# A change to a kernel

A Trainium2 kernel in Tile for eight cores. Each change is traced through the code before it is run; then its result is given, and at the end why.

## The inputs

From the reference program:

~~~python
D_MODEL = 1024
BATCH = 1
SEQ = 512
DEPTH = 2
CTX_LEN = 256
GRID_W = 64
HEAD_DIM = 64
D_MIX = D_MODEL
NA_HEADS = D_MIX // (4 * HEAD_DIM)
NA_WIDTH = NA_HEADS * HEAD_DIM
CONV_CH = D_MIX // 4
WA_HEADS = D_MIX // (2 * HEAD_DIM)
WA_KV_HEADS = WA_HEADS // 4
WA_QW = WA_HEADS * HEAD_DIM
WA_KVW = WA_KV_HEADS * HEAD_DIM
NA_WIN_ROWS = 8
NA_WIN_COLS = 16
CONV_WIDTH = 3
WA_WINDOW = 128
WA_BLOCK = 128
FFN_DIM = 4 * D_MODEL
ROPE_BASE = 10000.0
EPS = 1e-6
NEG_INF = -1e30
IN_SPLITS = (NA_WIDTH, NA_WIDTH, NA_WIDTH, CONV_CH, CONV_CH, CONV_CH, WA_QW, WA_KVW, WA_KVW)
IN_OFF = tuple(int(v) for v in np.cumsum((0,) + IN_SPLITS))
IN_WIDTH = IN_OFF[-1]
kernel_name = "hymba_natten_shortconv_swa_prefix_dit"
_drawn_inputs = setup_float32
def setup_float32(seed: int = 0) -> dict:
    key = jax.random.key(0)
    ks = jax.random.split(key, 21)
    f32 = jnp.float32
    def nrm(k, shape, s):
        return jax.random.normal(k, shape, f32) * s
    return {
        "x": nrm(ks[0], (BATCH, SEQ, D_MODEL), 1.0),
        "c": nrm(ks[1], (BATCH, D_MODEL), 1.0),
        "ctx": nrm(ks[2], (BATCH, CTX_LEN, D_MODEL), 1.0),
        "c_ctx": nrm(ks[3], (D_MODEL,), 1.0),
        "w_mod": nrm(ks[4], (DEPTH, D_MODEL, 6 * D_MODEL), 0.5 * D_MODEL ** -0.5),
        "b_mod": nrm(ks[5], (DEPTH, 6 * D_MODEL), 0.02),
        "g_norm1": 1.0 + nrm(ks[6], (DEPTH, D_MODEL), 0.02),
        "g_norm2": 1.0 + nrm(ks[7], (DEPTH, D_MODEL), 0.02),
        "w_in": nrm(ks[8], (DEPTH, D_MODEL, IN_WIDTH), D_MODEL ** -0.5),
        "na_q_gain": 1.0 + nrm(ks[9], (DEPTH, HEAD_DIM), 0.02),
        "na_k_gain": 1.0 + nrm(ks[10], (DEPTH, HEAD_DIM), 0.02),
        "na_rpb": nrm(ks[11], (DEPTH, NA_HEADS, 2 * NA_WIN_ROWS - 1, 2 * NA_WIN_COLS - 1), 0.1),
        "conv_w": nrm(ks[12], (DEPTH, CONV_WIDTH, CONV_CH), CONV_WIDTH ** -0.5),
        "conv_bias": nrm(ks[13], (DEPTH, CONV_CH), 0.02),
        "wa_q_gain": 1.0 + nrm(ks[14], (DEPTH, HEAD_DIM), 0.02),
        "wa_k_gain": 1.0 + nrm(ks[15], (DEPTH, HEAD_DIM), 0.02),
        "wa_sink": nrm(ks[16], (DEPTH, WA_HEADS), 0.5),
        "g_out": 1.0 + nrm(ks[17], (DEPTH, D_MIX), 0.02),
        "w_o": nrm(ks[18], (DEPTH, D_MIX, D_MODEL), D_MIX ** -0.5),
        "w_fc1": nrm(ks[19], (DEPTH, D_MODEL, FFN_DIM), D_MODEL ** -0.5),
        "w_fc2": nrm(ks[20], (DEPTH, FFN_DIM, D_MODEL), FFN_DIM ** -0.5),
    }
def setup_float32(seed=0):
    import zlib
    import numpy as np
    out = dict(_drawn_inputs(seed))
    spreads = {}
    factors = {'g_norm1': 6.416,
     'g_norm2': 4.627,
     'na_q_gain': 8.0,
     'na_k_gain': 8.0,
     'na_rpb': 8.0,
     'conv_bias': 64.0,
     'wa_q_gain': 8.0,
     'wa_k_gain': 8.0,
     'wa_sink': 8.0,
     'g_out': 6.621}
    for name, (base, spread) in spreads.items():
        noise = np.random.default_rng([zlib.crc32(name.encode()), seed]).standard_normal(out[name].shape)
        drawn = base * np.exp(spread * noise) if base else spread * noise
        out[name] = __import__('jax').numpy.asarray(drawn.astype(out[name].dtype))
    for name, factor in factors.items():
        out[name] = (out[name] * factor).astype(out[name].dtype)
    return out
def setup_inputs():
    return {k: jnp.asarray(v).astype(jnp.bfloat16) for k, v in setup_float32(0).items()}
~~~

## The kernel

This version passes the check below. Parts that the changes do not touch are left out, as marked.

~~~python
import numpy as np
import ml_dtypes
import concourse.bass as bass
from concourse import mybir
A = mybir.AluOpType
AF = mybir.ActivationFunctionType
BF = mybir.dt.bfloat16
F32 = mybir.dt.float32
HF = mybir.dt.float16
FR = mybir.dt.float32r
ALL = ("core_a", "core_b", "hbm")
J4 = ("core_a", "core_b")
# ... lines 13 to 15 left out
T0 = 32
# ... lines 17 to 33 left out
def _tables():
    d = np.arange(64)
    inv = 10000.0 ** (-(np.arange(16) / 16.0))
# ... lines 37 to 68 left out
    sel = np.zeros((24, 2, 3, 128), np.float32)
# ... lines 70 to 76 left out
    return rope, sq, wm, nm, eh, sel, ind
def run(g):
    for _ in g:
        pass
def chain(*gs):
    for g in gs:
        yield from g
def pipe(gs):
    live = []
    gs = list(gs)
    while gs or live:
        if gs:
            live.insert(0, gs.pop(0))
        for g in list(live):
            try:
                next(g)
# ... lines 93 to 98 stand in the diff
    def __iter__(self):
        return self
    def __next__(self):
        return next(self.g)
def weave(main, fill, every, drain=True):
    n = 0
    for _ in main:
        n += 1
        if n % every == 0:
            next(fill, None)
        yield
    if drain:
        yield from fill
def kernel(tc, ins, outs):
# ... lines 113 to 116 left out
    hf = lambda a: np.ascontiguousarray(a).astype(np.float16)
    cn = np.zeros((128, 584), np.uint16)
    cn[:, 0:384] = hf(sq_np.reshape(128, 384)).view(np.uint16)
    cn[:, 384:390] = bf(ind_np.reshape(128, 6)).view(np.uint16)
    cn[:, 390:454] = bf(nm_np).view(np.uint16)
    cn[0:31, 454:582] = bf(eh_np).view(np.uint16)
    off = np.zeros((128, 2), np.float32)
    off[0, 1] = off[1, 0] = -30000.0
    cn[:, 582:584] = bf(off).view(np.uint16)
    cn_d = nc.inline_tensor(cn.view(ml_dtypes.bfloat16), "c_small")
    rope_d = nc.inline_tensor(hf(rope_np), "c_rope")
# ... lines 128 to 134 stand in the diff
    t128 = nc.tensor.snap(p_t * 128)
    t256 = nc.tensor.snap(p_t * 256)
    from contextlib import ExitStack
    with ExitStack() as es:
        W = es.enter_context(tc.sbuf_pool(name="weights", bufs=1))
        C = es.enter_context(tc.sbuf_pool(name="consts", bufs=1))
        K = es.enter_context(tc.sbuf_pool(name="keep", bufs=1))
        T = es.enter_context(tc.sbuf_pool(name="tmp", bufs=2))
        PS = es.enter_context(tc.psum_pool(name="ps", bufs=1))
        def b1(name="b1"):
            return PS.tile([128, 512], F32, name=name, tag="b1", bufs=4)
        def b2(name="b2"):
            return PS.tile([128, 1024], F32, name=name, tag="b2", bufs=2)
        ET = mybir.EngineType
        es.enter_context(tc.manual_schedule(engines={ET.PE, ET.SP, ET.Pool}))
        dma = nc.sync.dma_start
        nc.scalar.preload_act_table_set("natural_log_exp_and_others")
        cs = C.tile([128, 584], BF, name="cs")
        xin = T.tile([128, 6, 128], BF, name="xin", tag="P", bufs=2)
        v1 = C.tile([16, 128], BF, name="v1")
        v2 = C.tile([20, 128], BF, name="v2")
        nc.gpsimd.memset(v2[:], 0.0)
        adma = nc.scalar.dma_start
        dma(out=xin[:, 2:6], in_=ins["x"][0].rearrange("(t p) c -> p t c", p=128))
        dma(out=xin[:, 0:2], in_=ins["ctx"][0].rearrange("(t p) c -> p t c", p=128))
        adma(out=cs[:], in_=cn_d[:, :])
        v0 = C.tile([2, 128], BF, name="v0")
        dma(out=v0[0:1], in_=ins["c"][:, :])
        dma(out=v0[1:2], in_=ins["c_ctx"].rearrange("(o p) -> o p", o=1))
        sqc = cs[:, 0:384].bitcast(HF).rearrange("p (a c) -> p a c", a=3)
        ind = cs[:, 384:390].rearrange("p (a c) -> p a c", a=2)
        nm = cs[:, 390:454]
        eh = cs[0:31, 454:582]
        wmod = [W.tile([128, 6, 8, 128], BF, name="wmod", tag="wmod") for l in range(2)]
        def load_mod(l, m0, m1):
            dma(out=wmod[l][:, m0:m1].rearrange("p m r c -> p (m r c)"), in_=ins["w_mod"][l][:, 1024 * m0:1024 * m1])
        def fence(ap):
# ... lines 172 to 180 stand in the diff
        w2 = [W.tile([128, 4, 1024], BF, name=f"w2{l}") for l in range(2)]
        def load_win(l, part):
            src = ins["w_in"][l].rearrange("(k p) c -> p k c", p=128)
            na = lambda b, dst: dma(out=win[l][:, :, dst], in_=src[:, :, bass.ds(j_s * 64 + 256 * b, 64)])
            if part == 0:
                dma(out=win[l][:, :, 0], in_=src[:, :, bass.ds(g_s * 64 + 2048, 64)])
                na(1, 1)
                na(2, 2)
                dma(out=win[l][:, :, 3], in_=src[:, :, bass.ds(g_s * 64 + 2176, 64)])
            else:
                dma(out=win[l][:, :, 4:6].rearrange("p k a c -> p k (a c)"), in_=src[:, :, bass.ds(j_s * 128 + 1536, 128)])
                na(4, 6)
                na(0, 7)
                na(5, 8)
                na(3, 9)
        def load_wo(l):
            s = ins["w_o"][l]
            dma(out=wo[l][:, :, 0], in_=s[512:1024].rearrange("(j p) c -> p j c", p=128))
            dma(out=wo[l][64:128, :, 1], in_=s[0:256].rearrange("(j p) c -> p j c", p=64))
            dma(out=wo[l][0:64, :, 1], in_=s[256:512].rearrange("(j p) c -> p j c", p=64))
        def load_ffn(l):
            dma(out=w1[l][:], in_=ins["w_fc1"][l].rearrange("(k p) c -> p k c", p=128))
            dma(out=w2[l][:], in_=ins["w_fc2"][l].rearrange("(k p) c -> p k c", p=128))
# ... lines 204 to 219 stand in the diff
        dma(out=v2[2:4, 0:64], in_=ins["g_out"][:, bass.ds(j_s * 64 + 256, 64)])
        rk = C.tile([128, 2, 512], HF, name="rk")
        rq = C.tile([128, 2, 256], HF, name="rq")
        wm = C.tile([128, 2, 640], BF, name="wm")
        sink_b = C.tile([128, 4], BF, name="sink_b")
        sel_f = T.tile([24, 6, 128], F32, name="sel_f", tag="ms", bufs=2)
        ident, rot, hmean = sqc[:, 0, :], sqc[:, 1, :], sqc[:, 2, :]
        identb = C.tile([128, 128], BF, name="identb")
# ... lines 228 to 231 left out
        hmean = C.tile([128, 128], BF, name="hmeanb")
        nc.vector.tensor_copy(hmean[:], sqc[:, 2, :])
        eps_t = C.tile([128, 1], F32, name="eps_t")
        nc.vector.memset(eps_t[:], EPS)
# ... lines 236 to 241 left out
            pt = PS.tile([128, 512], F32, name="b1", tag="b1", bufs=4)
# ... lines 243 to 247 left out
        hx = [K.tile([128, 8, 576], HF, name="hx")] * 2
        ox = [K.tile([128, 8, 512], BF, name="ox")] * 2
# ... lines 250 to 257 left out
        s2gb = [K.tile([128, 8, 2], HF, name=f"s2g{l}") for l in range(2)]
# ... lines 259 to 261 left out
        def gather(dst, src, pattern):
            recv = next(sems)
            kw = {"rearrange": pattern} if "S" in pattern.split("->")[0] else {"repeat": pattern}
            inc = cc.remote_dma_broadcast_einops(dst, src, remote_sem=recv, **kw)
            cc.wait_inc(recv, inc, acquire=[dst])
        def send_stats(chunks, sg):
            n = len(chunks)
            st = T.tile([1, 256], FR, name="st") if n == 1 else T.tile([1, 768], FR, name="st3", tag="ms", bufs=2)
            for i, c in enumerate(chunks):
                sq = T.tile([128, 256], BF, name="sq", tag="sq")
                nc.scalar.activation(sq[:], xT[c][:], AF.Square)
                ps = b1()
                nc.tensor.matmul(ps[0:1, 0:256], lhsT=ones[:], rhs=sq[:], start=True, stop=True)
                nc.vector.tensor_copy(st[:, i * 256:(i + 1) * 256], ps[0:1, 0:256])
            gather(sg, st[:, 0:256 * n], "R p f -> S (R p) f")
            return sg
# ... lines 278 to 291 stand in the diff
        pv = b1()
        pvb = pv[:].bitcast(BF)
        nc.tensor.transpose(pvb[:, 0:2], v0[:], identb[0:2, 0:2])
        cT = C.tile([128, 2], F32, name="cT")
        nc.vector.tensor_copy(cT[:], pvb[:, 0:2])
        cm = C.tile([128, 2], F32, name="cm")
        nc.vector.tensor_scalar(cm[:], cT[:], -80.0, None, A.max)
        nc.scalar.activation(cm[:], cm[:], AF.Exp, scale=-1.0)
        nc.vector.tensor_scalar(cm[:], cm[:], 1.0, None, A.add)
        nc.vector.reciprocal(cm[:], cm[:])
        silu = C.tile([128, 2], HF, name="silu")
        nc.vector.tensor_tensor(silu[:], cm[:], cT[:], A.mult)
        pv = b1()
        pvb = pv[:].bitcast(BF)
        nc.tensor.transpose(pvb[:, 0:16], v1[:], identb[0:16, 0:16])
        vT1 = C.tile([128, 16], F32, name="vT1")
        nc.vector.tensor_copy(vT1[:], pvb[:, 0:16])
        mod = [C.tile([128, 6, 2], F32, name=f"mod{l}") for l in range(2)]
        amp = [C.tile([128, 2, 2], F32, name=f"amp{l}") for l in range(2)]
        def modulate(l, lo, hi):
            n = hi - lo
            ps = b1()
# ... lines 314 to 317 left out
            mp = T.tile([128, 8, 12], F32, name="mp", bufs=1)
            nc.vector.tensor_copy(mp[:, :, 0:2 * n], ps[:, 0:16 * n].rearrange("p (r f) -> p r f", r=8))
            mg = mgb[n]
            gather(mg[:], mp[:, :, 0:2 * n], "R p S f -> S p R f")
            sm = T.tile([128, 6, 2], F32, name="msum")
            nc.vector.tensor_reduce(sm[:, 0:n].rearrange("p m c -> p (m c)"), mg[:].rearrange("p r f -> p f r"), axis=mybir.AxisListType.X, op=A.add)
            nc.vector.tensor_tensor(mod[l][:, lo:hi], sm[:, 0:n], vT1[:, 6 * l + lo:6 * l + hi].unsqueeze(2).to_broadcast([128, n, 2]), A.add)
# ... lines 325 to 330 stand in the diff
            t = T.tile([128, 256], F32, name="hpre", tag="rt1")
            k = cond(c)
            nc.vector.scalar_tensor_tensor(t[:], xT[c][:], amp[l][:, 0, k:k + 1], rs[:], A.mult, A.mult)
            h = T.tile([128, 256], HF, name="hown", bufs=3)
            nc.vector.tensor_scalar(h[:], t[:], mod[l][:, 0, k:k + 1], None, A.add)
            return h
        sg0 = send_stats([1, 2, 0], sgh[:])
        modulate(0, 0, 2)
# ... lines 339 to 345 stand in the diff
            nc.gpsimd.memset(hx[l][:, :, T0 - 1:T0], 0.0)
            nc.gpsimd.memset(hx[l][:, :, T0 + 512:T0 + 513], 0.0)
        def send_h1(l, c, rs):
            h = make_h(l, c, rs)
            dst = hc[l][:, :, T0:T0 + 256] if c == 0 else hx[l][:, :, T0 + 256 * (c - 1):T0 + 256 * c]
            gather(dst, h[:], "R p f -> S p R f")
# ... lines 352 to 357 stand in the diff
        dma(out=sink_b[:], in_=ins["wa_sink"].rearrange("l h -> (l h)").partition_broadcast(128))
        fence(hc[0][0:1, 0, T0:T0 + 1])
        dma(out=sel_f[:], in_=sel_d[:, :, :, :].rearrange("r a g c -> r (a g) c"))
        load_mod(0, 2, 6)
        load_wo(0)
        load_ffn(0)
        pv2 = b1()
        pv2b = pv2[:].bitcast(BF)
        nc.tensor.transpose(pv2b[:, 0:20], v2[:], identb[0:20, 0:20])
        vT2 = C.tile([128, 20], F32, name="vT2")
        nc.vector.tensor_copy(vT2[:], pv2b[:, 0:20])
        nc.vector.tensor_scalar(vT2[:, 4:6], vT2[:, 4:6], 0.125, None, A.mult)
        nc.vector.tensor_scalar(vT2[:, 8:10], vT2[:, 8:10], 0.125, None, A.mult)
        nbias = C.tile([128, 2, 2, 768], BF, name="nbias")
        prp = b1()
        prpb = prp[:].bitcast(BF)
# ... lines 374 to 393 left out
        kTc = [K.tile([128, 256], HF, name="kTc")] * 2
        kTx = [K.tile([128, 512], HF, name="kTx")] * 2
        vc = [K.tile([128, 2, 128], HF, name="vc")] * 2
        vx = [K.tile([128, 4, 128], HF, name="vx")] * 2
        def blk(l, k, t):
            return win[l][:, k, 2 * t:2 * t + 2].rearrange("p a c -> p (a c)")
        def proj(l, t, rhs_of, n):
            ps = b1()
            for k in range(8):
                nc.tensor.matmul(ps[:, 0:n], lhsT=blk(l, k, t), rhs=rhs_of(k), start=(k == 0), stop=(k == 7))
            return ps
        def head_sq(ps, n, p0=0):
            sq = T.tile([128, 256], BF, name="sqh")
            nc.scalar.activation(sq[p0:128, 0:n], ps[p0:128, 0:n], AF.Square)
            return sq
        def head_norm(sq, n, p0=0):
# ... lines 410 to 416 stand in the diff
        def scaled(dst, ps, gain, r, n, p0=0):
            nc.vector.scalar_tensor_tensor(dst, ps[p0:128, 0:n], gain, r[p0:128, 0:n], A.mult, A.mult)
        def rope(qn, tab, dsts):
            pr = b1()
            nc.tensor.matmul(pr[:, 0:256], lhsT=rot, rhs=qn[:], start=True, stop=True)
            t1 = T.tile([128, 256], F32, name="rt1", tag="rt1")
            nc.vector.tensor_tensor(t1[:], qn[:], tab[:, 0], A.mult)
            t2 = T.tile([128, 256], F32, name="rt2", bufs=1)
            nc.vector.tensor_tensor(t2[:], pr[:, 0:256], tab[:, 1], A.mult)
            for dst, p0, pn in dsts:
                nc.vector.tensor_tensor(dst, t1[p0:p0 + pn], t2[p0:p0 + pn], A.add)
        def kgen(l, c):
            h, base = (hc[l], T0) if c == 0 else (hx[l], T0 + 256 * (c - 1))
            ps = proj(l, 0, lambda k: h[:, k, base:base + 256], 256)
            sq = head_sq(ps, 256)
            yield
            r = head_norm(sq, 256)
            gain = vT2[:, 6 + l:7 + l]
            if c == 0:
                scaled(kTc[l][:], ps, gain, r, 256)
            else:
                qn = T.tile([128, 256], HF, name="qn")
                scaled(qn[:], ps, gain, r, 256)
                yield
                yield
                rope(qn, rk[:, :, 256 * (c - 1):256 * c], [(kTx[l][:, 256 * (c - 1):256 * c], 0, 128)])
        def vgen(l, c):
            h, base = (hc[l], T0) if c == 0 else (hx[l], T0 + 256 * (c - 1))
            pv_ = b1()
            for t in range(2):
                for k in range(8):
                    nc.tensor.matmul(pv_[:, 128 * t:128 * t + 128], lhsT=h[:, k, base + 128 * t:base + 128 * t + 128], rhs=blk(l, k, 1), start=(k == 0), stop=(k == 7))
            dst = vc[l][:, 0:2] if c == 0 else vx[l][:, 2 * (c - 1):2 * c]
            nc.scalar.copy(dst, pv_[:, 0:256].rearrange("p (t c) -> p t c", t=2))
            yield
        def qargs(l, is_x):
            return (256, hx[l], t256) if is_x else (128, hc[l], t128)
        def qwgen(l, is_x, res):
            n, h, off = qargs(l, is_x)
            qw = T.tile([64, 2, 256], HF, name="qw")
            res["qw"] = qw
            ps = proj(l, 2, lambda k: h[:, k, bass.ds(off + T0, n)], n)
            sq = head_sq(ps, n)
            yield
            r = head_norm(sq, n)
            gain = vT2[:, 4 + l:5 + l]
            if is_x:
                qn = T.tile([128, 256], HF, name="qn")
                scaled(qn[:], ps, gain, r, 256)
                yield
                yield
                rope(qn, rq, [(qw[:, 0, :], 0, 64), (qw[:, 1, :], 64, 64)])
            else:
                for hh in range(2):
                    s = slice(64 * hh, 64 * hh + 64)
                    nc.vector.scalar_tensor_tensor(qw[:, hh, 0:n], ps[s, 0:n], gain[s], r[s, 0:n], A.mult, A.mult)
        def qngen(l, is_x, res):
            n, h, off = qargs(l, is_x)
            ps4 = proj(l, 3, lambda k: h[:, k, bass.ds(off + T0, n)], n)
            sq = head_sq(ps4, n, 64)
            cb = T.tile([64, 256], F32, name="cb", tag="wb_", bufs=1)
            nc.scalar.copy(cb[:, 0:n], ps4[0:64, 0:n])
            res["cb"] = cb
            yield
            r4 = head_norm(sq, n, 64)
            qn = T.tile([128, 256], HF, name="qna")
            res["qn"] = qn
            scaled(qn[64:128, 0:n], ps4, vT2[64:128, 8 + l:9 + l], r4, n, 64)
        def convgen(l, is_x, res):
            n, h, off = qargs(l, is_x)
            ps5 = proj(l, 4, lambda k: h[:, k, bass.ds(off + (T0 - 1), n + 2)], n + 2)
            cx = T.tile([128, 258], F32, name="cx", bufs=1)
            hi = slice(0, 64)
            nc.scalar.copy(cx[hi, 0:n + 2], ps5[64:128, 0:n + 2])
            u = T.tile([128, 258], F32, name="cu", bufs=1)
            nc.vector.tensor_tensor(u[hi, 0:n + 2], ps5[hi, 0:n + 2], cx[hi, 0:n + 2], A.mult)
            y = T.tile([128, 256], F32, name="cy", bufs=1)
            cw = lambda t: vT2[hi, 10 + 3 * l + t:11 + 3 * l + t]
            nc.vector.tensor_scalar(y[hi, 0:n], u[hi, 0:n], cw(0), vT2[hi, 16 + l:17 + l], A.mult, A.add)
# ... lines 496 to 502 stand in the diff
            nc.vector.tensor_scalar(op[hi, n:2 * n], y[hi, 0:n], vT2[hi, 2 + l:3 + l], None, A.mult)
            yield
        def softmax_block(S, nk, mask, sink_ap):
            ms = T.tile([128, 776], F32, name="ms", tag="ms", bufs=2)
            m = T.tile([128, 1], F32, name="m", bufs=4)
            nc.vector.tensor_tensor_reduce(out=ms[:, 0:nk], in0=S[:, 0:nk], in1=mask, scale=1.0,
                                           scalar=sink_ap if sink_ap is not None else -3.0e38, op0=A.add, op1=A.max, accum_out=m[:])
            n = nk
            if sink_ap is not None:
                nc.vector.tensor_copy(ms[:, nk:nk + 1], sink_ap)
                n = nk + 1
            nm_ = T.tile([128, 1], F32, name="negm", bufs=4)
            nc.vector.tensor_scalar(nm_[:], m[:], -1.0, None, A.mult)
            P = T.tile([128, 776], HF, name="P", tag="P", bufs=2)
            s = T.tile([128, 1], F32, name="ssum", bufs=4)
            nc.scalar.activation(P[:, 0:n], ms[:, 0:n], AF.Exp, bias=nm_[:], accum_out=s[:])
            rc = T.tile([128, 1], F32, name="rcp", bufs=4)
# ... lines 520 to 528 left out
        def attention(l, is_x, res):
            ni = 2 if is_x else 1
            nq = 128 * ni
            kW = 5 if is_x else 2
            kN = 6 if is_x else 2
            qw, qn, op, sqo = res["qw"], res["qn"], res["op"], res["sq"]
            ptw = T.tile([128, 5, 2, 256], HF, name="ptw", tag="ptw", bufs=1)
            ptn = T.tile([128, 6, 256], HF, name="ptn", bufs=1)
            wr, nr = slice(0, 64), slice(64, 128)
            def na(i):
                S = b2()
                lq = qn[nr, 128 * i:128 * i + 128]
                nc.tensor.matmul(S[:, 0:256], lhsT=lq, rhs=kTc[l][nr, :], start=True, stop=True)
                if is_x:
                    nc.tensor.matmul(S[:, 256:512], lhsT=lq, rhs=kTx[l][nr, 0:256], start=True, stop=True)
                    nc.tensor.matmul(S[:, 512:768], lhsT=lq, rhs=kTx[l][nr, 256:512], start=True, stop=True)
                P = softmax_block(S, 128 * kN, nbias[:, l, i, 0:128 * kN], None)
                yield
                yield
                pt = transposed(P, 128 * kN)
                nc.vector.tensor_copy(ptn[:, 0:kN, 128 * i:128 * i + 128], pt)
            def wa(h, i):
                S = b2()
                lq = qw[:, h, 128 * i:128 * i + 128]
                nc.tensor.matmul(S[:, 0:256], lhsT=lq, rhs=kTc[l][wr, :], start=True, stop=True)
                if is_x:
                    nc.tensor.matmul(S[:, 256:512], lhsT=lq, rhs=kTx[l][wr, bass.ds(t128, 256)], start=True, stop=True)
                    nc.tensor.matmul(S[:, 512:640], lhsT=lq, rhs=kTx[l][wr, bass.ds(t128 + 256, 128)], start=True, stop=True)
                P = softmax_block(S, 128 * kW, wm[:, i, 0:128 * kW], sink[:, 2 * l + h:2 * l + h + 1])
                yield
# ... lines 559 to 584 stand in the diff
            dst = ox[l] if is_x else oc
            ps = b1()
            for t in range(2):
                nc.tensor.matmul(ps[0:3, 0:n], lhsT=ind[:, t], rhs=res["sq"][:, t, 0:n], start=(t == 0), stop=(t == 1))
            gather(dst[:], res["op"][:, 0:2 * n], "R p f -> S p R f")
            st = T.tile([3, 256], FR, name="sto", tag="sto", bufs=1)
            nc.vector.tensor_copy(st[:, 0:n], ps[0:3, 0:n])
# ... lines 592 to 607 stand in the diff
            pn = b1("pno")
            for hf in (c - 1,) if c else (0, 1):
                n = 256 if c else 128
                o = 0 if c else 128 * hf
                src = ox[l] if c else oc
                rw, rc_ = slice(64, 128), slice(0, 64)
                for j in range(4):
                    nc.tensor.matmul(pw[:, o:o + n], lhsT=wo[l][:, j, 0], rhs=src[:, 2 * j + hf, 0:n], start=(j == 0), stop=(j == 3))
                for j in range(4):
                    nc.tensor.matmul(pn[:, o:o + n], lhsT=wo[l][rw, j, 1], rhs=src[rw, 2 * j + hf, n:2 * n], start=(j == 0), stop=(j == 3))
                    nc.tensor.matmul(pw[:, 512 + o:512 + o + n], lhsT=wo[l][rc_, j, 1], rhs=src[rc_, 2 * j + hf, n:2 * n], start=(j == 0), stop=(j == 3))
# ... lines 619 to 629 stand in the diff
            yield from send_z(l, c)
        h2, rs2, inv = {}, {}, {}
        def send_z(l, c):
            k = cond(c)
            z = T.tile([128, 256], BF, name="z", tag="z")
            nc.vector.tensor_scalar(z[:], xT[c][:], amp[l][:, 1, k:k + 1], None, A.mult)
            h2[l, c] = h2b[c]
            gather(h2[l, c][:], z[:], "R p f -> S p R f")
            sg = send_stats([c], sgzb[c][:])
            sgz[c] = sg
            yield
            r = log_ms(sg, 0)
            inv[l, c] = T.tile([128, 256], BF, name="inv")
            nc.scalar.activation(inv[l, c][:], r[:], AF.Exp, scale=0.5, bias=offs[:, k:k + 1])
            rs2[l, c] = T.tile([128, 256], F32, name="rs2", bufs=3)
            nc.scalar.activation(rs2[l, c][:], r[:], AF.Exp, scale=-1.0)
        b1r = [C.tile([128, 512], HF, name=f"b1r{l}") for l in range(2)]
# ... lines 647 to 656 stand in the diff
            nc.vector.tensor_copy(b1r[l][0:2], ps[0:2, :])
        ya = {}
        def ffn(l, c):
            hh = h2[l, c]
            hm = T.tile([128, 4, 256], BF, name="hm", bufs=1)
            ps = b2()
            for m in range(4):
                for k in range(8):
                    nc.tensor.matmul(ps[:, 256 * m:256 * m + 256], lhsT=w1[l][:, k, 128 * m:128 * m + 128], rhs=hh[:, k], start=(k == 0), stop=False)
                nc.tensor.matmul(ps[:, 256 * m:256 * m + 256], lhsT=b1r[l][:, 128 * m:128 * m + 128], rhs=inv[l, c][:], start=False, stop=True)
                if m % 2 == 0:
                    yield
                else:
                    rl = T.tile([128, 512], BF, name="rl", bufs=1)
                    nc.scalar.activation(rl[:], ps[:, 256 * (m - 1):256 * (m + 1)], AF.Relu)
                    nc.vector.scalar_tensor_tensor(hm[:, m - 1:m + 1].rearrange("p a b -> p (a b)"), ps[:, 256 * (m - 1):256 * (m + 1)], 0.0, rl[:], A.max, A.mult)
                    yield
# ... lines 674 to 689 left out
        def ffn_out(l, c):
            if l == 1:
                xt = T.tile([128, 2, 128], BF, name="xt", tag="sq")
                for t in range(2):
                    ps = b1()
                    for r in range(8):
                        nc.tensor.matmul(ps[:, 0:128], lhsT=ya[l, c][:, r, 128 * t:128 * t + 128], rhs=dgt[:], start=(r == 0), stop=(r == 7))
                    nc.vector.scalar_tensor_tensor(xt[:, t], ps[:, 0:128], rcol[c][:, t:t + 1], xtok[c][:, t], A.mult, A.add)
                fin = hx[0][:].rearrange("p a b -> p (a b)")[:, 2048 * (c - 1):2048 * c].bitcast(BF).rearrange("p (t r c) -> p t r c", t=2, r=8)
                gather(fin, xt[:], "R p t c -> S p t R c")
                dma(out=out[0, 256 * (c - 1):256 * c].rearrange("(t p) c -> p t c", p=128), in_=fin.rearrange("p t r c -> p t (r c)"))
                yield
                return
            ps = b1()
            for r in range(8):
                nc.tensor.matmul(ps[:, 0:256], lhsT=identb, rhs=ya[l, c][:, r], start=(r == 0), stop=(r == 7))
            k = cond(c)
            t = T.tile([128, 256], F32, name="hpre", tag="rt1")
            nc.vector.scalar_tensor_tensor(t[:], ps[:, 0:256], mod[l][:, 5, k:k + 1], rs2[l, c][:], A.mult, A.mult)
            nc.vector.tensor_tensor(xT[c][:], xT[c][:], t[:], A.add)
            yield
            sg = send_stats([c], sgh[:, 256 * c:256 * c + 256])
            yield
            (rs,) = stats_rs(sg, 1)
            send_h1(1, c, rs)
            yield
        dgt = C.tile([128, 128], HF, name="dgt")
        identf = C.tile([128, 128], F32, name="identf")
# ... lines 718 to 724 stand in the diff
            nc.vector.tensor_copy(xtok[c][:].rearrange("p t c -> p (t c)"), pt[:, 0:256])
            pc = b1("pc")
            for t in range(2):
                nc.tensor.matmul(pc[:, 2 * t:2 * t + 2], lhsT=sgz[c][:, 128 * t:128 * t + 128], rhs=o8[:, 0:2], start=True, stop=True)
            rcol[c] = T.tile([128, 2], F32, name="rcol")
            nc.scalar.activation(rcol[c][:], pc[:, 0:4].rearrange("p (t o) -> p t o", o=2)[:, :, 0], AF.Ln, bias=eps_t[:])
            nc.scalar.activation(rcol[c][:], rcol[c][:], AF.Exp, scale=-1.0)
            yield
# ... lines 733 to 776 stand in the diff
~~~

## The check

Each version is built for the chip and then run in the instruction-level simulator with its race detector on. The run must end, and the outputs must be finite and agree with the reference within bounds. A version can fail by a data race, a semaphore race, a deadlock, NaN or inf, wrong values, a read of memory that it has not written, or a refusal by the build. The simulator fills memory that was never written with NaN and refuses most reads of bytes that still belong to an earlier tile. Tile gives a tile its slot at its first write; tiles of one tag take their slots in the order in which the code first writes them, while other ready work may be reordered; a deadlock over slots is found when the kernel is built.

## Change 1, to the kernel above

~~~diff
--- before.py
+++ after.py
@@ -93,6 +93,13 @@
             except StopIteration:
                 live.remove(g)
         yield
+def wait(n):
+    for _ in range(n):
+        yield
+def turns(*gs):
+    for g in gs:
+        next(g, None)
+        yield
 class Steps:
     def __init__(self, g):
         self.g = g
@@ -128,7 +135,6 @@
     wm_d = nc.inline_tensor(bf(wm_np), "c_wm")
     sel_d = nc.inline_tensor(np.ascontiguousarray(sel_np), "c_sel")
     pid_s = nc.sync.partition_id()
-    pid_a = nc.scalar.partition_id()
     pid_t = nc.tensor.partition_id()
     j_s, p_s, g_s = pid_s // 2, pid_s % 2, pid_s // 4
     p_t = nc.tensor.snap(pid_t % 2)
@@ -172,9 +178,11 @@
             scr = T.tile([1, 4], ap.dtype, name="scr", tag="scr" + str(ap.dtype), bufs=4)
             dma(out=scr[0:1, 0:1], in_=ap)
         load_mod(0, 0, 2)
-        adma(out=v1[0:12], in_=ins["b_mod"].rearrange("l (m c) -> (l m) c", m=6)[:, bass.ds(pid_a * 128, 128)])
-        adma(out=v1[12:14], in_=ins["g_norm1"][:, :])
-        adma(out=v1[14:16], in_=ins["g_norm2"][:, :])
+        pid_g = nc.gpsimd.partition_id()
+        gdma = nc.gpsimd.dma_start
+        gdma(out=v1[0:12], in_=ins["b_mod"].rearrange("l (m c) -> (l m) c", m=6)[:, bass.ds(pid_g * 128, 128)])
+        gdma(out=v1[12:14], in_=ins["g_norm1"][:, :])
+        gdma(out=v1[14:16], in_=ins["g_norm2"][:, :])
         win = [W.tile([128, 8, 10, 64], BF, name=f"win{l}") for l in range(2)]
         wo = [W.tile([128, 4, 2, 128], BF, name=f"wo{l}") for l in range(2)]
         w1 = [W.tile([128, 8, 512], BF, name=f"w1{l}") for l in range(2)]
@@ -204,16 +212,13 @@
         rpb_in = C.tile([22, 31], BF, name="rpb_in")
         for l in range(2):
             dma(out=rpb_in[11 * l:11 * l + 11], in_=ins["na_rpb"][l, 0][bass.ds(4 - p_s * 4, 11), :])
-        pid_g = nc.gpsimd.partition_id()
-        j_g = pid_g // 2
-        gdma = nc.gpsimd.dma_start
         gdma(out=v2[4:6, 0:64], in_=ins["wa_q_gain"][:, :])
         gdma(out=v2[4:6, 64:128], in_=ins["wa_q_gain"][:, :])
         gdma(out=v2[6:8, 64:128], in_=ins["na_k_gain"][:, :])
         gdma(out=v2[6:8, 0:64], in_=ins["wa_k_gain"][:, :])
         gdma(out=v2[8:10, 64:128], in_=ins["na_q_gain"][:, :])
-        adma(out=v2[10:16, 0:64], in_=ins["conv_w"].rearrange("l t c -> (l t) c"))
-        adma(out=v2[16:18, 0:64], in_=ins["conv_bias"][:, :])
+        dma(out=v2[10:16, 0:64], in_=ins["conv_w"].rearrange("l t c -> (l t) c"))
+        dma(out=v2[16:18, 0:64], in_=ins["conv_bias"][:, :])
         dma(out=v2[0:2], in_=ins["g_out"][:, bass.ds(j_s * 128 + 512, 128)])
         dma(out=v2[18:20, 0:64], in_=ins["g_out"][:, bass.ds(j_s * 128 + 576, 64)])
         dma(out=v2[2:4, 64:128], in_=ins["g_out"][:, bass.ds(j_s * 64, 64)])
@@ -278,14 +283,14 @@
         def log_ms(sg, i):
             ps = b1()
             nc.tensor.matmul(ps[:, 0:256], lhsT=o8[:], rhs=sg[:, i * 256:(i + 1) * 256], start=True, stop=True)
-            r = T.tile([128, 256], F32, name="ln_x", tag="rs_h")
+            r = T.tile([128, 256], F32, name="ln_x", tag="rs_h", bufs=3)
             nc.scalar.activation(r[:], ps[:, 0:256], AF.Ln, bias=eps_t[:])
             return r
         def stats_rs(sg, n):
             res = []
             for i in range(n):
                 r = log_ms(sg, i)
-                rs = T.tile([128, 256], F32, name="rs_x")
+                rs = T.tile([128, 256], F32, name="rs_x", tag="rs_h", bufs=3)
                 nc.scalar.activation(rs[:], r[:], AF.Exp, scale=-0.5)
                 res.append(rs)
             return res
@@ -325,6 +330,10 @@
             for i in range(2):
                 if lo <= 3 * i + 1 < hi:
                     nc.vector.tensor_scalar(amp[l][:, i], mod[l][:, 3 * i + 1], 1.0, vT1[:, 12 + 2 * i + l:13 + 2 * i + l], A.add, A.mult)
+            if hi == 6:
+                s2 = T.tile([128, 2], HF, name="s2")
+                nc.vector.tensor_copy(s2[:], mod[l][:, 3])
+                gather(s2gb[l][:], s2[:], "R p f -> S p R f")
         def cond(c):
             return 1 if c == 0 else 0
         def make_h(l, c, rs):
@@ -339,7 +348,6 @@
         rs0 = stats_rs(sg0, 3)
         fence(sg0[0:1, 0:1].bitcast(F32))
         load_win(0, 0)
-        dma(out=rk[:], in_=rope_d[0].rearrange("a p t -> p a t"))
         for l in range(1):
             nc.gpsimd.memset(hc[l][:, :, T0 - 1:T0], 0.0)
             nc.gpsimd.memset(hc[l][:, :, T0 + 256:T0 + 257], 0.0)
@@ -352,6 +360,7 @@
         for i, c in enumerate((1, 2, 0)):
             send_h1(0, c, rs0[i])
         fence(hx[0][0:1, 0, T0:T0 + 1])
+        dma(out=rk[:], in_=rope_d[0].rearrange("a p t -> p a t"))
         load_win(0, 1)
         dma(out=rq[:], in_=rope_d[1].rearrange("a p t -> p a t")[:, :, bass.ds(p_s * 256, 256)])
         dma(out=wm[:], in_=wm_d[bass.ds(p_s, 1)].rearrange("o q i k -> (o q) i k"))
@@ -410,7 +419,7 @@
             rows = slice(p0, 128)
             pm = b1()
             nc.tensor.matmul(pm[rows, 0:n], lhsT=hmean[rows, p0:128], rhs=sq[rows, 0:n], start=True, stop=True)
-            r = T.tile([128, 256], F32, name="rs_h", tag="rs_h")
+            r = T.tile([128, 256], F32, name="rs_h", tag="rs_h", bufs=3)
             nc.scalar.activation(r[rows, 0:n], pm[rows, 0:n], AF.Ln, bias=eps_t[rows])
             nc.scalar.activation(r[rows, 0:n], r[rows, 0:n], AF.Exp, scale=-0.5)
             return r
@@ -496,7 +505,7 @@
             for t in (1, 2):
                 nc.vector.scalar_tensor_tensor(y[hi, 0:n], u[hi, t:t + n], cw(t), y[hi, 0:n], A.mult, A.add)
             op = T.tile([128, 512], BF, name="op")
-            sqo = T.tile([128, 2, 256], BF, name="sqo")
+            sqo = T.tile([128, 2, 256], BF, name="sqo", bufs=1)
             res["op"], res["sq"] = op, sqo
             nc.gpsimd.tensor_tensor(y[hi, 0:n], res["cb"][:, 0:n], y[hi, 0:n], A.mult)
             nc.scalar.activation(sqo[hi, 1, 0:n], y[hi, 0:n], AF.Square)
@@ -559,26 +568,33 @@
                 yield
                 pt = transposed(P, 128 * kW)
                 nc.scalar.copy(ptw[:, 0:kW, h, 128 * i:128 * i + 128], pt)
-            yield from pipe([na(i) for i in range(ni)] + [wa(h, i) for h in range(2) for i in range(ni)])
-            po = b1("po")
-            for kt in range(kN):
-                lv = vc[l][:, kt, 0:64] if kt < 2 else vx[l][:, kt - 2, 0:64]
-                nc.tensor.matmul(po[64:128, 0:nq], lhsT=lv, rhs=ptn[:, kt, 0:nq], start=(kt == 0), stop=(kt == kN - 1))
-            nc.scalar.activation(sqo[64:128, 1, 0:nq], po[64:128, 0:nq], AF.Square)
-            nc.vector.tensor_scalar(op[64:128, nq:2 * nq], po[64:128, 0:nq], vT2[64:128, 2 + l:3 + l], None, A.mult)
-            pw = b1("pw")
-            pwv = pw[0:64, 0:2 * nq].rearrange("p (h q) -> p h q", h=2)
-            for kt in range(kW):
-                if kt < 2:
-                    lv = vc[l][:, kt, 64:128]
-                else:
-                    lv = vx[l][:, bass.ds(p_t + (kt - 2), 1), 64:128].rearrange("p o c -> p (o c)")
-                nc.tensor.matmul(pwv, lhsT=lv, rhs=ptw[:, kt, :, 0:nq], start=(kt == 0), stop=(kt == kW - 1))
-            for h in range(2):
-                g_ = vT2[0:64, l:l + 1] if h == 0 else vT2[0:64, 18 + l:19 + l]
-                nc.vector.tensor_scalar(op[64 * h:64 * h + 64, 0:nq], pwv[:, h], g_, None, A.mult)
-                nc.scalar.activation(sqo[64 * h:64 * h + 64, 0, 0:nq], pwv[:, h], AF.Square)
-            yield
+            def pvna():
+                po = b1("po")
+                for kt in range(kN):
+                    lv = vc[l][:, kt, 0:64] if kt < 2 else vx[l][:, kt - 2, 0:64]
+                    nc.tensor.matmul(po[64:128, 0:nq], lhsT=lv, rhs=ptn[:, kt, 0:nq], start=(kt == 0), stop=(kt == kN - 1))
+                nc.scalar.activation(sqo[64:128, 1, 0:nq], po[64:128, 0:nq], AF.Square)
+                nc.vector.tensor_scalar(op[64:128, nq:2 * nq], po[64:128, 0:nq], vT2[64:128, 2 + l:3 + l], None, A.mult)
+                yield
+            def pvwa(i):
+                pw = b1("pw")
+                pwv = pw[0:64, 0:256].rearrange("p (h q) -> p h q", h=2)
+                qs = slice(128 * i, 128 * i + 128)
+                for kt in range(kW):
+                    if kt < 2:
+                        lv = vc[l][:, kt, 64:128]
+                    else:
+                        lv = vx[l][:, bass.ds(p_t + (kt - 2), 1), 64:128].rearrange("p o c -> p (o c)")
+                    nc.tensor.matmul(pwv, lhsT=lv, rhs=ptw[:, kt, :, qs], start=(kt == 0), stop=(kt == kW - 1))
+                for h in range(2):
+                    g_ = vT2[0:64, l:l + 1] if h == 0 else vT2[0:64, 18 + l:19 + l]
+                    nc.vector.tensor_scalar(op[64 * h:64 * h + 64, qs], pwv[:, h], g_, None, A.mult)
+                    nc.scalar.activation(sqo[64 * h:64 * h + 64, 0, qs], pwv[:, h], AF.Square)
+                yield
+            if is_x:
+                yield from pipe([na(0), na(1), wa(0, 0), wa(1, 0), pvna(), wa(0, 1), wa(1, 1), pvwa(0), wait(1), pvwa(1)])
+            else:
+                yield from pipe([na(0), wa(0, 0), wa(1, 0), pvna(), wait(1), pvwa(0)])
         rso = {}
         def mixgen(l, is_x, res):
             n = 256 if is_x else 128
@@ -592,16 +608,23 @@
             sg = sgox if is_x else sgoc
             gather(sg[:], st[:, 0:n], "R p f -> S (R p) f")
             yield
-            for c in (1, 2) if is_x else (0,):
-                pm = b2()
+            cs_ = (1, 2) if is_x else (0,)
+            third = b1()
+            rt3 = T.tile([128, 512], F32, name="rt3", tag="ms", bufs=2)
+            for c in cs_:
+                pm = b1()
+                o3 = 256 * (c - 1) if is_x else 0
                 for g in range(3):
                     for hf in (c - 1,) if is_x else (0, 1):
-                        o = 256 * g + (0 if is_x else 128 * hf)
-                        nc.tensor.matmul(pm[:, o:o + n], lhsT=sel[:, 3 * hf + g], rhs=sg[:], start=True, stop=True)
-                rt = T.tile([128, 768], F32, name="rso", tag="ms", bufs=2)
-                nc.scalar.activation(rt[:], pm[:, 0:768], AF.Ln, bias=eps_t[:])
+                        d, o = (pm, 256 * g) if g < 2 else (third, o3)
+                        o += 0 if is_x else 128 * hf
+                        nc.tensor.matmul(d[:, o:o + n], lhsT=sel[:, 3 * hf + g], rhs=sg[:], start=True, stop=True)
+                rt = T.tile([128, 512], F32, name="rso", tag="rso", bufs=2)
+                nc.scalar.activation(rt[:], pm[:], AF.Ln, bias=eps_t[:])
                 nc.scalar.activation(rt[:], rt[:], AF.Exp, scale=-0.5)
-                rso[l, c] = rt
+                nc.scalar.activation(rt3[:, o3:o3 + 256], third[:, o3:o3 + 256], AF.Ln, bias=eps_t[:])
+                nc.scalar.activation(rt3[:, o3:o3 + 256], rt3[:, o3:o3 + 256], AF.Exp, scale=-0.5)
+                rso[l, c] = rt, rt3[:, o3:o3 + 256]
             yield
         def wogen(l, c):
             pw = b2("pwo")
@@ -619,11 +642,11 @@
             k = cond(c)
             a = T.tile([128, 256], F32, name="wa_", tag="rt1")
             b = T.tile([128, 256], F32, name="wb_", tag="wb_", bufs=1)
-            rt = rso[l, c]
+            rt, rt3 = rso[l, c]
             nc.vector.tensor_tensor(a[:], pw[:, 0:256], rt[:, 0:256], A.mult)
             nc.vector.tensor_tensor(b[:], pn[:, 0:256], rt[:, 256:512], A.mult)
             nc.vector.tensor_tensor(a[:], a[:], b[:], A.add)
-            nc.vector.tensor_tensor(b[:], pw[:, 512:768], rt[:, 512:768], A.mult)
+            nc.vector.tensor_tensor(b[:], pw[:, 512:768], rt3, A.mult)
             nc.vector.tensor_tensor(a[:], a[:], b[:], A.add)
             nc.vector.scalar_tensor_tensor(xT[c][:], a[:], mod[l][:, 2, k:k + 1], xT[c][:], A.mult, A.add)
             yield
@@ -647,10 +670,7 @@
         for l in range(2):
             nc.gpsimd.memset(b1r[l][:], 0.0)
         def ffn_bias(l):
-            s2 = T.tile([128, 2], HF, name="s2")
-            nc.vector.tensor_copy(s2[:], mod[l][:, 3])
             s2g = s2gb[l]
-            gather(s2g[:], s2[:], "R p f -> S p R f")
             ps = b1()
             for k in range(8):
                 nc.tensor.matmul(ps[0:2, :], lhsT=s2g[:, k], rhs=w1[l][:, k], start=(k == 0), stop=(k == 7))
@@ -718,7 +738,7 @@
         nc.gpsimd.tensor_copy(identf[:], sqc[:, 0, :])
         rcol, xtok, sgz = {}, {}, {}
         def finprep(c):
-            xtok[c] = T.tile([128, 2, 128], F32, name="xtok")
+            xtok[c] = T.tile([128, 2, 128], F32, name="xtok", tag="rt1")
             pt = b1("pt")
             for t in range(2):
                 nc.tensor.transpose(pt[:, 128 * t:128 * t + 128], xT[c][:, 128 * t:128 * t + 128], identf[:])
@@ -733,44 +753,50 @@
         def once(f, *a):
             f(*a)
             yield
-        def wait(n):
-            for _ in range(n):
-                yield
         sel = C.tile([24, 6, 128], FR, name="sel")
-        nc.vector.tensor_copy(sel[:], sel_f[:])
+        nc.gpsimd.tensor_copy(sel[:], sel_f[:])
         sink = C.tile([128, 4], F32, name="sink")
-        nc.vector.tensor_copy(sink[:], sink_b[:])
+        nc.gpsimd.tensor_copy(sink[:], sink_b[:])
         xq, cq = {}, {}
-        run(pipe([kgen(0, 1), vgen(0, 1), kgen(0, 2), vgen(0, 2), qwgen(0, True, xq), qngen(0, True, xq), convgen(0, True, xq),
-                  kgen(0, 0), vgen(0, 0)]))
-        run(weave(attention(0, True, xq), chain(wait(4), once(modulate, 0, 2, 6)), 1))
+        run(pipe([kgen(0, 1), vgen(0, 1), kgen(0, 2), vgen(0, 2), kgen(0, 0), qwgen(0, True, xq), qngen(0, True, xq), vgen(0, 0),
+                  convgen(0, True, xq)]))
+        run(weave(attention(0, True, xq), chain(wait(5), once(modulate, 0, 2, 6)), 1))
         mix = mixgen(0, True, xq)
         next(mix)
+        ffn_bias(0)
         run(pipe([qwgen(0, False, cq), qngen(0, False, cq), convgen(0, False, cq)]))
         run(mix)
-        fence(ox[0][0:1, 0, 0:1])
+        run(pipe([wogen(0, 1), wait(1), wogen(0, 2)]))
+        fence(h2[0, 2][0:1, 0, 0:1])
         load_mod(1, 0, 3)
         load_mod(1, 3, 6)
-        catt = Steps(attention(0, False, cq))
-        run(weave(pipe([wogen(0, 1), wogen(0, 2)]), chain(once(ffn_bias, 0), catt), 1, False))
         fence(wmod[1][0:1, 0, 0, 0:1])
         load_win(1, 0)
         fence(wmod[1][0:1, 3, 0, 0:1])
         load_win(1, 1)
-        run(weave(ffn(0, 1), chain(catt, wait(1), mixgen(0, False, cq)), 1))
-        run(weave(ffn(0, 2), chain(wogen(0, 0), once(modulate, 1, 0, 6), ffn_out(0, 1)), 1))
-        fence(win[1][0:1, 0, 9, 0:1])
+        catt = Steps(attention(0, False, cq))
+        run(weave(ffn(0, 1), catt, 1))
+        cmix, cwo, f1, f2, f0 = mixgen(0, False, cq), wogen(0, 0), ffn_out(0, 1), ffn_out(0, 2), ffn_out(0, 0)
+        m1, b1g = once(modulate, 1, 0, 6), once(ffn_bias, 1)
+        run(weave(ffn(0, 2), turns(cmix, m1, f1, cmix, f1, cwo, f1, cwo), 1))
+        run(chain(f1, cwo))
+        run(weave(ffn(0, 0), turns(wait(1), wait(1), f2, wait(1), f2, wait(1), f2), 1))
+        run(f2)
+        fence(hx[1][0:1, 0, T0 + 256:T0 + 257])
         load_wo(1)
         load_ffn(1)
-        run(weave(ffn(0, 0), chain(wait(2), ffn_out(0, 2)), 1))
         xq = {}
         run(weave(pipe([kgen(1, 1), vgen(1, 1), kgen(1, 2), vgen(1, 2), qwgen(1, True, xq), qngen(1, True, xq), convgen(1, True, xq)]),
-                  chain(wait(2), ffn_out(0, 0)), 1))
+                  turns(wait(1), wait(1), f0, wait(1), f0, wait(1), f0, wait(1)), 1))
+        run(f0)
         nc.vector.tensor_scalar(dgt[:], identf[:], mod[1][:, 5, 0:1], None, A.mult)
         run(pipe([kgen(1, 0), vgen(1, 0)]))
-        run(weave(attention(1, True, xq), chain(wait(3), once(ffn_bias, 1)), 1))
-        run(mixgen(1, True, xq))
-        run(pipe([wogen(1, 1), wogen(1, 2)]))
+        run(attention(1, True, xq))
+        mix = mixgen(1, True, xq)
+        next(mix)
+        run(b1g)
+        run(mix)
+        run(pipe([wogen(1, 1), wait(1), wogen(1, 2)]))
         run(weave(ffn(1, 1), chain(wait(2), finprep(1), finprep(2)), 1))
         run(weave(ffn(1, 2), chain(wait(2), ffn_out(1, 1)), 1))
         run(ffn_out(1, 2))
~~~

### Trace

1. Hunks in order.
 - `wait` moves to module scope; `turns` is new.
 - `pid_a` goes. The `v1` loads move to `gdma`, two `v2` loads move to SP, and `j_g` goes.
 - Tag `rs_h` has three slots, and `rs_x` joins it.
 - The `s2` send moves into `modulate` when `hi == 6`.
 - The `rk` load moves behind the `hx` fence.
 - `sqo` gets one slot.
 - `attention` splits its value products into `pvna` and `pvwa(i)`.
 - `mixgen` uses `b1` banks in place of `b2`, with `rso` tiles in tag `rso` and `rt3` in tag `ms`.
 - `xtok` joins `rt1`. The `sel` and `sink` copies move to Pool.
 - The final schedule is rewritten, with fences on `h2[0, 2]` and on `hx[1]` column 288.

2. Loads. `v1` rows 0-11, 12-13 and 14-15 are all written before the `vT1` transpose. The source and `v1` are both bf16, so no cast occurs. `pid_g` and `gdma` now come before every printed use, and no printed line still names `pid_a` or `j_g`. `v2` rows 10-17 get the same bytes as before, over the earlier memset, which Tile orders.

3. Does `rs_h` run out in `stats_rs(sg0, 3)`? The first writes are ln0, rs0, ln1, rs1, ln2, rs2.
 - ln0 takes slot 0, rs0 slot 1 and ln1 slot 2. rs1 takes slot 0 once ln0 is read, and ln2 takes slot 2 once ln1 is read.
 - rs2 then needs slot 1, which rs0 holds until `make_h(0, 1, rs0[0])`, written later.
 - That reader is a DVE instruction, and DVE is not in the manual set (PE, SP, Pool). Its inputs `amp[0]`, `mod[0]` and `xT[1]` come from earlier code; `hpre` and `hown` have free slots.
 - It can therefore run first and free slot 1. Strict rotation gives the same wait one tile sooner, at ln2.
 - The old `rs_x` with two slots also needed rs0 freed before its third tile.
 Later users read their tile in the same step. No cycle.

4. First projection pipe, `b1` with four slots, newest generator first.
 - Round 4: `kgen(0, 0)` takes a bank.
 - Round 5: `qwgen` takes one, then `pm` of `kgen(0, 0)` makes three; `scaled` frees two. `rope` of `kgen(0, 2)` follows.
 - Round 6: `qngen` takes one, and `qwgen` adds `pm`: three again.
 - Round 8: `convgen` takes one, and `qwgen` adds `pr`.
 At most three banks depend on later PE work. `sqh` holds two tiles at most: those of `kgen(0, 0)` and `qwgen` in round 5, those of `qwgen` and `qngen` in round 6. `qn` also peaks at two, in round 3.

5. Is `ptn` or `ptw` read before it is written? `na` and `wa` have three steps each.
 - x: `na(0)` copies in round 2, `na(1)` in round 3, and `pvna` enters in round 4. `wa(0, 0)` copies in round 4, `wa(1, 0)` in round 5, and `pvwa(0)` enters in round 7. `wa(0, 1)` copies in round 7, `wa(1, 1)` in round 8, and `wait(1)` delays `pvwa(1)` to round 9.
 - Context: `na(0)` copies in round 2, `pvna` enters in round 3, `wa(1, 0)` copies in round 4, `pvwa(0)` enters in round 5.
 Every read follows its writes.

6. `pvwa(i)` shapes. `pwv` is [64, 2, 128] and `ptw[:, kt, :, qs]` is [128, 2, 128], so 256 columns fit one bank. `i` = 0 and 1 fill `op` and `sqo` columns 0-127 and 128-255. The `vx` index never depended on the query block, since S uses keys from `t128` for both blocks. Values are unchanged.

7. `mixgen`. For x, `pm` gets columns 0-255 and 256-511; `third` gets 0-255 at c = 1 and 256-511 at c = 2. For context, two 128-column matmuls fill each 256. Does `start=True` at c = 2 damage the first half? The Trainium skill on PSUM says the flag clears bits over the bank and leaves data alone, and nothing accumulates here. The ACT read of `third` against the next PE write to that bank is ordered by Tile's bank tracking. All of `pm[:]` is written before `Ln`. `rt3` slices are read in `wogen` as [128, 256], matching `pw[:, 512:768]`.

8. Space per partition: `rso` adds 4096 bytes and the third `rs_h` slot 1024. `rs_x` frees 2048, `sqo` 1024 and `xtok` 2048. The net is 0.

9. Single or shared slots.
 - `sqo`: the context `convgen` runs after `next(mix)`, whose `ind` matmuls read the x tile; layer 1 comes after `cmix`.
 - `rt3` leaves one `ms` slot, and no softmax runs before its `wogen` reads.
 - `sel_f` holds an `ms` slot until the Pool copy, which is queued ahead of attention.
 - `xtok[1]` and `xtok[2]` fill both `rt1` slots until `ffn_out(1, c)`. No printed later line opens `rt1`, since the l = 1 branch skips `hpre`. The tail of `ffn` is left out.

10. The `s2` send. `mod[l][:, 3]` is written just above it. `modulate(0, 2, 6)` precedes `ffn_bias(0)`, and `modulate(1, 0, 6)` precedes `b1g`. There are still two such gathers, in the same order on all cores, so the count drawn from `sems` is unchanged; its definition is left out.

11. The tail schedule. The turns in `ffn(0, 2)` run cmix, m1, f1, cmix, f1, cwo, f1, cwo. `rso[0, 0]` exists before `cwo`, and `amp[1]` before the third step of `f1` sends h1. `run(chain(f1, cwo))` sets `inv[0, 0]` before `ffn(0, 0)`. `inv` has two slots, and `inv[0, 1]` was freed by `ffn(0, 1)`. `f2` and `f0` finish before `kgen(1, 1)` and `kgen(1, 0)` respectively.

12. Context attention beside `ffn(0, 1)`: `ffn` holds one `b2`, leaving one for S. Each S is released by the DVE reduce, which needs no later PE work, so PE cannot block itself. Slots come from a free pool rather than a fixed rotation.

13. Fences. `h2[0, 2]` exists after its `wogen`. `load_mod(1, ...)` reuses the `wmod` slot after the `modulate(0, 2, 6)` matmuls, earlier in PE order. The `hx` fence waits on `f2`, already traced. Can a peer's later `fin` write meet the fence's read? The gather names its destination in `acquire=[dst]`, as for the older fences on `hx` and `ox`, which later gathers also overwrite.

14. Weighing. No step found a failure. The riskiest new access is the `rs2` write in the three-slot `rs_h`, closed by `make_h` on the freely scheduled DVE. Next come `b2` beside `ffn(0, 1)` and `xtok` in `rt1`, the latter resting partly on left-out lines. The forecast is that the version passes.

Verdict before the run: it passes the check (chance of passing: 82 in 100).

### Result

The version failed with a data race.

~~~text
concourse.bass_interp.WorkerRaceCondition: Worker process crashed during simulation: 1 (exit code 1), 2 (exit code 1), 4 (exit code 1), 5 (exit code 1), 6 (exit code 1), 7 (exit code 1), 8 (exit code 1)
Worker 1 raised bass_rust.RaceCondition: Multi-core race on hx_190: prior op issued by core 0, current op issued by core 2 (detected on core 0)
WRITE(hx_190) without proper synchronization with prior op READ(hx_190) that updates DMAHW3_88 to 112, but this WRITE only waited on DMAHW3_88 >= 96. The prior op is SDMA packets on HWDGE queue of SP (qSPDynamicHW) engines 0 (#50 on engine 0).
Prior Instruction I-1646 :  SP DMACopy wait:S[DMAHW3_88]>=96 out=[dt.float16@scr_1645_set:[[4, 1], [1, 1]]] in=[dt.float16@hx_190_set+288:[[4608, 1], [1, 1]]] queue=qSPDynamicHW mode=Copy oob_is_err=True cce_op=AluOpType.bypass single_packet=False ant_dge_precooked=False  update:S[DMAHW3_88]+=16 layer=timed_kernel
Current Instruction I-2327 :  PL RemoteDMABroadcastHostgenTriggerAnt wait:S[DVE_88]>=269 out=[dt.bfloat16@hx_190_set:[[4608, 128], [1, 2048]]] in=[dt.bfloat16@xt_2306_set:[[256, 128], [1, 256]]] contiguous_bytes=256 remote_sem=136 remote_sem_name=collective_35_88 local_sem_update=SyncUpdate(sync_type='semaphore', id=163, ant_name='DMAHOSTGEN0_88', update_mode='sem-add-imm', update_value=16, update_reg=None) src_stride_d=0 src_stride_i=262144 src_stride_j=256 dst_stride_s=256 dst_stride_i=262144 dst_stride_j=2048 dim_i=128 dim_j=2 dst_shared=False cce=0 cce_dtype=0 replica_group_size=8 port_pee [cut]
Prior Instruction Traceback:
File "kernel.py", line 785, in kernel
fence(hx[1][0:1, 0, T0 + 256:T0 + 257])
File "kernel.py", line 179, in fence
dma(out=scr[0:1, 0:1], in_=ap)
Current Instruction Traceback:
File "kernel.py", line 801, in kernel
~~~

## Trying a fix

Core 0's new fence reads `hx` element 288 and raises DMAHW3_88 to 112. Core 2's `fin` gather for c = 1 writes elements 0 to 2047 of each partition, and is ordered only after 96. Five loads follow the fence, three in `load_wo(1)` and two in `load_ffn(1)`, and none waits for its count; their users carry its place in SP order to the peers, but not its completion. `acquire=[dst]` holds core 0's own later accesses, not a peer's push. A repair can order that read or move it off rewritten bytes. The `fin` writes end at 4096, while row 7, column 288 is element 7 * 576 + 288 = 4320, filled by the same h1 gather. The fence on `h2[0, 2]` and the older fences have at least eight later SP DMAs, so they likely are covered.

~~~diff
--- before.py
+++ after.py
@@ -783,5 +783,5 @@
         run(weave(ffn(0, 0), turns(wait(1), wait(1), f2, wait(1), f2, wait(1), f2), 1))
         run(f2)
-        fence(hx[1][0:1, 0, T0 + 256:T0 + 257])
+        fence(hx[1][0:1, 7, T0 + 256:T0 + 257])
         load_wo(1)
         load_ffn(1)
~~~

The fence still waits for the h1 gather of c = 2, because row 7 lies in its destination, and no later gather writes element 4320: the two `fin` views cover 0 to 4095. No tile, slot, count or order changes. What remains is a race the first one hid, most likely at the `h2[0, 2]` fence, whose element the layer 1 gather rewrites, or in the last `fin` step. The first fault came late, so this is expected to pass. Chance of passing: 87 in 100.

The patched version passed the check.

The run confirms that moving this read ends the race and that none hidden behind it shows; the patched version was not run on a chip. The patch takes the read off every byte that a later push rewrites, and gives up nothing: the fence still waits for the c = 2 h1 gather. The text before the patch says that core 2's gather "writes elements 0 to 2047 of each partition"; that is the whole view, and core 2's own share is 256 to 383 and 1280 to 1407, which holds element 288. That eight later DMAs cover `h2[0, 2]` is inferred from its passing unchanged. A read of a tile that no peer fills, such as `kTx`, would also end the race, but at this place it would wait only for the `kgen` writes of layer 0, not for the h1 gather.

## Why change 1 failed

The rule that the message applies: a peer's write needs a semaphore path from the local read's completion, and nothing reads `scr`. Before the change the fence ahead of `load_wo(1)` read `win[1]`, which only its own core writes.

On a chip only the checker objects. The loads' 128 partitions use the fence's engine, and the Trainium skill's DMA page says a later descriptor's completion means earlier ones have finished reading. Core 2's `xt` needs all eight blocks of `ya`, core 0's evidently among them, computed after those weights (the gather is left out).

The trace in hindsight. Step 13 asked the right question, "Can a peer's later `fin` write meet the fence's read?", and closed it wrongly with "The gather names its destination in `acquire=[dst]`". The appeal to "the older fences on `hx` and `ox`" proved nothing either. Those reads are followed by many more SP loads and fences, whose waits likely carry their counts.

The printed code showed it: `scr` is never read, `hx` is one tile, and `fin` starts at its element 0. PE reads of `hx` differ, because their results travel on to the peers.

Step 14 therefore ranked the wrong access as riskiest. The rounds in step 5, counted from 0, and the zero net in step 8 (5120 bytes added, 5120 freed) hold on recount. The patched version keeps the fence and its wait, and changes only which row it reads.

To carry over. When a fence or other dead-end DMA reads a buffer that peers push into again, look for a semaphore path from that read's completion to the next sender; `acquire=` on the receiver gives the detector none, nor does SP issue order alone. Failing that, read bytes that no later push covers.
